# Hybrid layer: gated recurrence, paged attention, feed-forward for prompt and decode

A Trainium2 kernel in Tile, and a series of changes to it. Each change is traced through the code, then its result is given.

The kernel runs one layer over 512 prompt tokens and 8 decode tokens, handled as two halves of 260 columns. Weight chunks are loaded into `wraw` buffers, split into a high and a low part in `whi` and `wlo` slots, and multiplied by split activations as three matmuls per contraction step into PSUM banks. `begin` starts the loads and splits of coming units ahead of the product that needs them, and `defer` hangs further work behind a given unit. In the feed-forward part, tiles listed in `FAST` replace eight half-block products by seven, using the weight sums from `split_block` and the activation differences in `tb`. Dependencies between tiles order the engines, and `tc.issue_after` adds issue edges on a single engine.

## The inputs

The reference program's inputs, by name, type and shape:

~~~text
x_prompt: float32 [1, 512, 1024]
x_sample: float32 [8, 1, 1024]
c_prompt: float32 [1, 1024]
c_sample: float32 [8, 1024]
cache_k: float32 [1, 80, 128, 16, 64]
cache_v: float32 [1, 80, 128, 16, 64]
cache_logf: float32 [1, 80, 128, 16]
state_conv: float32 [1, 8, 3, 1024]
state_rglru: float32 [1, 8, 1024]
page_table: int32 [8, 8]
ada_w: float32 [1, 1024, 6144]
ada_b: float32 [1, 6144]
norm1_g: float32 [1, 1024]
norm2_g: float32 [1, 1024]
normf_g: float32 [1024]
w_in: float32 [1, 1024, 7184]
b_f: float32 [1, 16]
conv_w: float32 [1, 4, 1024]
conv_b: float32 [1, 1024]
rg_wr: float32 [1, 16, 64, 64]
rg_br: float32 [1, 1024]
rg_wi: float32 [1, 16, 64, 64]
rg_bi: float32 [1, 1024]
rg_lambda: float32 [1, 1024]
w_proj_a: float32 [1, 1024, 1024]
w_proj_b: float32 [1, 1024, 1024]
w_o: float32 [1, 1024, 1024]
w_ffn_in: float32 [1, 1024, 5632]
w_ffn_out: float32 [1, 2816, 1024]
~~~

## The kernel

This version passes the check below. Parts that the changes do not touch are left out, as marked.

~~~python
from contextlib import ExitStack, contextmanager, nullcontext
import numpy as np
import concourse.bass as bass
import concourse.tile as tile
from concourse import mybir
from concourse._compat import with_exitstack
F32 = mybir.dt.float32
F32R = mybir.dt.float32r
I32 = mybir.dt.int32
AF = mybir.ActivationFunctionType
ALU = mybir.AluOpType
AX = mybir.AxisListType
PSUM = bass.MemoryType.PSUM
DRAM = bass.MemoryType.DRAM
D = 1024
NP = 512
NS = 8
NT = NP + NS
H = 16
DH = 64
FF = 2816
KT = 8
NPAGE = 8
NPOOL = 80
EPS = 1e-6
HALF = NT // 2
HALVES = ((0, HALF), (HALF, NT))
COL_XR, COL_GR, COL_Q, COL_K, COL_V = 0, 1024, 2048, 3072, 4096
COL_FL, COL_GA, COL_GB = 5120, 5136, 6160
P_N1, P_N2, P_NF, P_CW, P_CB, P_BR, P_BI, P_LAM = 0, 1, 2, 3, 7, 8, 9, 10
P_AB, P_SC, P_H0, P_C = 11, 17, 41, 49
NPAR = 58
C_ID, C_ONE, C_TRI, C_S16, C_MSK, C_G, C_SEL = 0, 128, 256, 384, 400, 528, 656
NCONST = 688
def _consts():
# ... lines 36 to 45 left out
    n = np.arange(16)[None, :]
    for i, o in enumerate((0, 24)):
        w = p[:, None] % 32 - o
        c[:, C_SEL + 16 * i:C_SEL + 16 * i + 16] = (w >= 0) & (w < 8) & (w // 2 == n // 4) & (p[:, None] // 32 == n % 4)
# ... lines 50 to 54 left out
def kernel_body(ctx, tc, xT, par, gates, b_f, cst, cse, own, cache_k, cache_v, cache_lf, pt,
                      ada_w, w_in, w_pa, w_pb, w_o, w_fi, w_fo,
                      yT, kT, vT, lfT, convT, rgT):
    nc = tc.nc
    pe, act, dve, pool, sp = nc.tensor, nc.scalar, nc.vector, nc.gpsimd, nc.sync
    keep = ctx.enter_context(tc.tile_pool(name="keep", bufs=1))
    heap = ctx.enter_context(tc.tile_pool(name="heap", bufs=60))
    wp = ctx.enter_context(tc.tile_pool(name="wp", bufs=3))
    pgp = ctx.enter_context(tc.tile_pool(name="pgp", bufs=7))
    sm = ctx.enter_context(tc.tile_pool(name="sm", bufs=4))
    psp = ctx.enter_context(tc.tile_pool(name="psp", bufs=8, space=PSUM))
    drp = ctx.enter_context(tc.tile_pool(name="drp", bufs=1, space=DRAM))
    def slot(name, cols=NT, dt=F32, parts=128):
        return heap.tile([parts, cols], dt, name=name, tag="slot")
    def bank(name, parts=128, cols=512):
        return psp.tile([parts, cols], F32, name=name, tag="bank")
    def small(name, parts, cols, bufs=4):
        return sm.tile([parts, cols], F32, name=name, tag="s_" + name, bufs=bufs)
    cs = keep.tile([128, NCONST], F32, name="cs")
    prm = keep.tile([128, KT, NPAR], F32, name="prm")
# ... lines 75 to 77 left out
    def load_x():
        x.clear()
        for f in range(KT):
            t = slot("x")
            sp.dma_start(t, xT[:, f])
            x.append(t)
# ... lines 84 to 86 left out
    eps = keep.tile([128, 1], F32, name="eps")
    pool.memset(eps, EPS)
    one_col = keep.tile([128, 1], F32, name="one_col")
    pool.memset(one_col, 1.0)
    silc = keep.tile([128, KT, 32], F32, name="silc")
    pool.memset(silc, 0.0)
    act.activation(silc[:, :, 0:9], prm[:, :, P_C:P_C + 9], AF.Silu)
    mod = keep.tile([128, 6, KT, 9], F32, name="mod")
    def cols(src, c0, n=256, k0=0, nk=KT):
        return [(src, k0, nk, c0, n)]
# ... lines 97 to 106 left out
        kv = [cols(w_in, c + 128 * i, 128) for c in (COL_K, COL_V)]
        if i == 0:
            chunks.append(kv[0] + cols(w_pa, 0, 128))
            chunks += [cols(w_pa, c) for c in (128, 384, 640)]
            chunks.append(kv[1] + cols(w_pa, 896, 128))
        else:
            chunks.append(kv[0] + kv[1])
    chunks.append(cols(w_in, COL_GB + 768))
    for i in range(0, KT, 2):
        chunks.append(cols(w_pb, 128 * i))
    CH_WO = len(chunks)
    for i in range(0, KT, 2):
        chunks.append(cols(w_o, 128 * i))
    SECT = ((0, 6), (6, 12), (12, 17), (17, 22))
    PLAIN = 2
    CH_FI = len(chunks)
    for j0, j1 in SECT:
        for jt in range(j0, j1):
            chunks.append(cols(w_fi, 128 * jt, 128) + cols(w_fi, FF + 128 * jt, 128))
        for i in range(0, KT, 2):
            chunks.append(cols(w_fo, 128 * i, 256, 128 * j0, j1 - j0))
    FAST = (4, 5, 6, 7, 9, 10, 12, 13, 15, 16, 17, 18, 20)
    BLOCKS = ("A11", "A12", "S2", "S3", "S1", "A22", "S4")
    units = []
    for c, parts in enumerate(chunks):
        nk = parts[0][2]
        if parts[0][0] is w_fi and parts[0][3] // 128 in FAST:
            units += [(c, name, 4) for name in BLOCKS]
            continue
        for o in range(0, sum(p[4] for p in parts), 128):
            units.append((c, o, nk))
    U_WO = sum(len(range(0, sum(p[4] for p in c), 128)) for c in chunks[:CH_WO])
    U_FI = U_WO + KT
    U_LAST = len(units) - KT
    in_heap = set(range(U_WO + 3, U_WO + KT)) | {U_FI + 3} | set(range(U_LAST + 3, U_LAST + KT))
    raws, splits = {}, {}
    state = {"n": 0, "dma": 0, "split": 0, "load": 22, "lead": 11, "due": 0, "age": 1}
    stores = []
    def store(dst, src):
        stores.append((dst, src))
    def store_now(dst, src):
        act.dma_start(dst, src)
    def flush():
        while stores:
            sp.dma_start(*stores.pop(0))
    later = {}
    KEYS = dict(zip(range(42), (2, 2, 1, 0, 2, 2, 2, 2, 1, 1, 1, 1, 2, 2, 2, 1, 0, 1, 0, 1, 2, 2, 2, 2, 1, 1, 1, 1, 2, 2, 1, 2,
                                1, 1, 1, 2, 1, 1, 1, 1, 2, 0)))
    VALUES = (19, 21, 23, 25, 27, 29, 31, 35, 37, 39)
    LAST_POOL = 41
    def load_chunks(upto):
        while state["dma"] < len(chunks) and state["dma"] <= upto:
            c = state["dma"]
            raw = wp.tile([128, KT, 256], F32, name="wraw", tag="wraw", bufs=2)
# ... lines 161 to 168 left out
    def held(m):
        return tc.issue_after(after[m].ins) if m in after else nullcontext()
    def split_upto(n):
        while state["split"] < len(units) and state["split"] <= n:
# ... lines 173 to 182 left out
            for k0 in range(0, nk, step):
# ... lines 184 to 187 left out
                else:
                    hi = wp.tile([128, KT, 128], F32R, name="whi", tag="whi", bufs=3)
                    lo = wp.tile([128, KT, 128], F32R, name="wlo", tag="wlo", bufs=3)
                src = raw[:, k0:k1, o:o + 128]
                state["act"] = act.copy(hi[:, :k1 - k0], src)
                with held(m):
                    state["last"] = dve.tensor_tensor(lo[:, :k1 - k0], src, hi[:, :k1 - k0].bitcast(F32), ALU.subtract)
                his += [hi[:, k] for k in range(k1 - k0)]
# ... lines 196 to 198 left out
    def split_block(raw, name):
        if name == "A11":
            a11, a12, a21, a22 = (raw[:, k:k + 4, o:o + 128] for o in (0, 128) for k in (0, 4))
            s12, s34 = (pgp.tile([128, 8, 128], F32, name="ws", tag="pg") for _ in range(2))
            s1, s2, s3, s4 = s12[:, :4], s12[:, 4:], s34[:, :4], s34[:, 4:]
            blocks.update(A11=a11, A12=a12, A22=a22, S1=s1, S2=s2, S3=s3, S4=s4)
            pool.tensor_tensor(s1, a21, a22, ALU.add)
            pool.tensor_tensor(s2, s1, a11, ALU.subtract)
# ... lines 207 to 210 left out
        t = wp.tile([128, KT, 128], F32R, name="wb", tag=state["tag"], bufs=3)
# ... lines 212 to 214 left out
    def reach(n, last, time):
        while n < last:
            time -= 1.34 if isinstance(units[n + 1][1], str) else 0.67 * units[n + 1][2]
            if time < 0:
                break
            n += 1
        return n
    def defer(k, fn):
        later.setdefault(state["n"] + k, []).append(fn)
    def begin(last=None):
        n = state["n"]
        state["n"] += 1
        last = len(units) - 1 if last is None else last
        if n < 42:
            tick(KEYS[n], n in VALUES)
        load_chunks(units[reach(n, last, state["load"])][0])
        split_upto(reach(n, last, state["lead"]))
        flush()
        return n
    def half_product(n, j, a, out):
        hi, lo = splits[n]
        nk = units[n][2]
        t0, t1 = HALVES[j]
        for k in range(nk):
            ah, al = a(k, j) if callable(a) else (v[:, t0:t1] for v in a[k])
            for m, (wt, at) in enumerate(((hi, ah), (lo, ah), (hi, al))):
                state["mm"] = pe.matmul(out[:, :HALF], lhsT=wt[k], rhs=at, start=k == 0 and m == 0,
                                        stop=k == nk - 1 and m == 2)
    def run_later(n):
        for fn in later.pop(n, []):
            fn()
    @contextmanager
    def in_place():
        with tc.issue_after(state["mm"].ins), tc.issue_after(state["last"].ins), tc.issue_after(state["act"].ins):
            yield
    def product(name, a, evac, mid=None):
        n = begin()
        for j in range(2):
            b = bank(f"{name}_{j}")
            half_product(n, j, a, b)
            evac(j, b[:, :HALF])
            if j == 0 and mid is not None:
                mid()
        run_later(n)
    def to(t, fn):
        def evac(j, b):
            t0, t1 = HALVES[j]
            fn(t[:, t0:t1], b)
        return evac
    def split(name, raw, scale=None):
        hi = slot(name + "h", dt=F32R)
        lo = slot(name + "l", dt=F32R)
        if scale is None:
            act.copy(hi, raw)
            dve.tensor_tensor(lo, raw, hi.bitcast(F32), ALU.subtract)
        else:
            act.activation(hi, raw, AF.Copy, scale=scale)
            dve.scalar_tensor_tensor(lo, raw, scale, hi.bitcast(F32), ALU.mult, ALU.subtract)
        return hi, lo
    ada_acc = {}
    ada_raw = {}
    def ada_load(which, kq):
        if kq >= KT:
            return
        for g2 in range(2):
            raw = pgp.tile([128, 2, 512], F32, name="araw", tag="pg")
            c0 = which * 2048 + g2 * 1024
            sp.dma_start(raw, ada_w[kq * 128:kq * 128 + 128, c0:c0 + 1024].rearrange("p (g c) -> p g c", g=2))
            ada_raw.setdefault((which, kq), []).append(raw)
    def ada_piece(which, kq):
        if kq == 0:
            ada_acc[which] = bank(f"ada{which}")
        acc = ada_acc[which]
        if (which, kq) not in ada_raw:
            ada_load(which, kq)
        for g2, raw in enumerate(ada_raw.pop((which, kq))):
            for gg in range(2):
                g = 2 * g2 + gg
                pe.matmul(acc[32 * g:32 * g + 32, :], lhsT=silc[:, kq], rhs=raw[:, gg],
                          start=kq == 0, stop=kq == KT - 1, tile_position=(0, 32 * g))
    def ada_copy(which):
        sb = slot("adas", 512)
        act.copy(sb, ada_acc[which])
        ada_acc[which] = sb
    def ada_end(which):
        sb = ada_acc.pop(which)
        tp = bank(f"adat{which}")
        for b in range(4):
            pe.transpose(tp[:, b * 128:b * 128 + 128], sb[:, b * 128:b * 128 + 128], ident)
        tv = tp.rearrange("p (b g c) -> p b g c", b=4, g=4)
        for i in range(2):
            for hf in range(2):
                dve.tensor_tensor(
                    mod[:, which * 2 + i, 4 * hf:4 * hf + 4, :], tv[:, :, 2 * i + hf, 0:9],
                    prm[:, 4 * hf:4 * hf + 4, P_AB + which * 2 + i:P_AB + which * 2 + i + 1].to_broadcast([128, 4, 9]),
                    ALU.add)
    def sum_squares(name, f, acc, src, j, eng=dve):
        t0, t1 = HALVES[j]
        if f == 0:
            act.activation(acc[:, t0:t1], src[:, t0:t1], AF.Square)
        else:
            q_ = heap.tile([128, HALF], F32, name=name, tag="slot")
            act.activation(q_, src[:, t0:t1], AF.Square)
            eng.tensor_tensor(acc[:, t0:t1], acc[:, t0:t1], q_, ALU.add)
    def rstd_half(name, ssum, r, j, more=()):
        t0, t1 = HALVES[j]
        ps = bank(f"{name}_{j}")
        parts = [ssum[:, t0:t1], *more]
        for n, q_ in enumerate(parts):
            pe.matmul(ps[:, :HALF], lhsT=ones, rhs=q_, start=n == 0, stop=n == len(parts) - 1)
        act.activation(r[:, t0:t1], ps[:, :HALF], AF.Sqrt, bias=eps, scale=1.0 / D)
        dve.reciprocal(r[:, t0:t1], r[:, t0:t1])
    def amplitude(name, scl, g):
        amp = keep.tile([128, KT, 9], F32, name=name + "amp")
        dve.scalar_tensor_tensor(amp, mod[:, scl], 1.0, prm[:, :, g:g + 1].to_broadcast([128, KT, 9]),
                                 ALU.add, ALU.mult)
        return amp
    def modulate(t, f, amp, shf, j):
        e_ = HALF if j == 0 else NP
        t0 = 0 if j == 0 else HALF
        if j == 1:
            pool.tensor_tensor(t[:, NP:], t[:, NP:], amp[:, f, 1:9], ALU.mult)
            pool.tensor_tensor(t[:, NP:], t[:, NP:], mod[:, shf, f, 1:9], ALU.add)
        dve.tensor_scalar(t[:, t0:e_], t[:, t0:e_], amp[:, f, 0:1], mod[:, shf, f, 0:1], ALU.mult, ALU.add)
    ptb = keep.tile([1, NS * NPAGE], I32, name="ptb")
    sp.dma_start(ptb, pt.rearrange("a b -> (a b)")[None, :])
    idx = keep.tile([NS * NPAGE, 1], I32, name="idx")
    sp.dma_start(idx, pt.rearrange("a (b c) -> (a b) c", c=1))
    lfp = []
    def past_load():
        t = wp.tile([NS * NPAGE, 2048], F32, name="lfp", tag="wraw", bufs=2)
        pool.indirect_dma_start(out=t, out_offset=None, in_=cache_lf,
                                in_offset=bass.IndirectOffsetOnAxis(ap=idx[:, 0:1], axis=0),
                                bounds_check=NPOOL - 1)
        lfp.append(t.rearrange("p (k h) -> p h k", h=H))
    lks = []
    suf = []
    def past_turn(b):
        tp = bank(f"lft{b}")
        for n in range(8):
            pe.transpose(tp[:, 64 * n:64 * n + 64], lfp[0][:, 8 * b + n], ident[:64, :64])
        lk = slot("lk", 512)
        act.copy(lk, tp)
# ... lines 358 to 365 left out
    def past_sums(b):
        lk, after = lks[b]
        sf = bank(f"suf{b}")
        pe.matmul(sf, lhsT=cs[:, C_TRI:C_TRI + 128], rhs=lk, start=True, stop=False)
        pe.matmul(sf, lhsT=ones, rhs=after, start=False, stop=True)
        t = slot("suf", 512)
        act.copy(t, sf)
        suf.append(t)
# ... lines 374 to 376 left out
    amp1 = keep.tile([128, KT, 9], F32, name="n1amp")
    def first_mod(fh, acc, kqs):
        for kq in kqs:
            raw = pgp.tile([128, 2, 512], F32, name="araw", tag="pg")
            sp.dma_start(raw, ada_w[kq * 128:kq * 128 + 128, :2048].rearrange("p (v c) -> p v c", v=2)
                         [:, :, 512 * fh:512 * fh + 512])
            for g in range(4):
                pe.matmul(acc[32 * g:32 * g + 32, :256], lhsT=silc[:, kq],
                          rhs=raw[:, g // 2, 256 * (g % 2):256 * (g % 2) + 256],
                          start=kq == 0, stop=kq == KT - 1, tile_position=(0, 32 * g))
# ... lines 387 to 412 left out
    def q_weights(fh, raw, ko, i):
        sp.dma_start(raw[:, ko:ko + 4], w_in[512 * fh:512 * fh + 512, COL_Q + 128 * i:COL_Q + 128 * i + 256]
                     .rearrange("(k p) c -> p k c", p=128))
        hi = wp.tile([128, 4, 256], F32R, name="whi", tag="whi", bufs=3)
        lo = wp.tile([128, 4, 256], F32R, name="wlo", tag="wlo", bufs=3)
# ... lines 418 to 424 left out
    def q_matmuls(fh, i, j, k, b):
        hi, lo = qw[fh, i][k]
        ah, al = h[4 * fh + k]
        t0, t1 = HALVES[j]
        for m, (wt, at) in enumerate(((hi, ah), (lo, ah), (hi, al))):
            state["mm"] = pe.matmul(b[:, :HALF], lhsT=wt, rhs=at[:, t0:t1], start=k == 0 and m == 0,
                                    stop=k == 3 and m == 2)
    def wraw():
        return wp.tile([128, KT, 256], F32, name="wraw", tag="wraw", bufs=2)
# ... lines 434 to 497 left out
    qtd = drp.tile([NS, D], F32, name="qtd")
    fld = drp.tile([H, NT], F32, name="fld")
    lfd = drp.tile([H, NT], F32, name="lfd")
    ftd = drp.tile([H, NP], F32, name="ftd")
    mtd = drp.tile([128, 2], F32, name="mtd")
    mb = keep.tile([H, 2, NS], F32, name="mb")
    bf = keep.tile([H, 1], F32, name="bf")
    sp.dma_start(bf, b_f)
    lf = keep.tile([H, NT], F32, name="lf")
    LC = H * NT // 128
    flat = lambda a: a.rearrange("h t -> (h t)").rearrange("(p c) -> p c", p=128)
    def forget_logits():
# ... lines 510 to 514 left out
        for j, (t0, t1) in enumerate(HALVES):
# ... lines 516 to 520 left out
            act.copy(part[:, t0:t1], b[:2 * H, :HALF])
        def close():
            for j, (t0, t1) in enumerate(HALVES):
                b = bank(f"pfs{j}")
                pe.matmul(b[:H, :HALF], lhsT=cs[:2 * H, C_S16:C_S16 + H], rhs=part[:, t0:t1], start=True, stop=True)
                act.activation(fl[:, t0:t1], b[:H, :HALF], AF.Identity, bias=bf)
            sp.dma_start(fld, fl)
# ... lines 528 to 539 left out
    def sum_forget():
        sp.dma_start(lf, lfd)
        fcs = slot("fcs", NP, parts=H)
        dve.tensor_tensor_scan(fcs, one_col[:H].to_broadcast([H, NP]), lf[:, :NP], 0.0, ALU.mult, ALU.add)
        sp.dma_start(ftd, fcs)
    cl = keep.tile([128, KT], F32, name="cl")
    cneg = keep.tile([128, KT], F32, name="cneg")
# ... lines 547 to 556 left out
    S = []
    loads = {pool: [], sp: []}
    def page_load(cache, s, j, pg=None, c0=0, c1=D):
        if pg is None:
            pg = pgp.tile([128, D], F32, name="pg", tag="pg")
# ... lines 562 to 570 left out
    S = []
    summed = [0] * 4
    def key_halves(s, j, half):
        if not S:
            S.extend(slot("S", 512) for _ in range(2))
        pg = pgp.tile([128, 2, 512], F32, name="pg", tag="pg")
# ... lines 577 to 583 left out
    def key_page(s, j, half=None):
        if half is not None:
            return key_halves(s, j, half)
        if j == 0:
            t = pgp.tile([128, D], F32, name="qb", tag="pg")
# ... lines 589 to 592 left out
    def key_sums():
        for p in pend:
            p[0] += 1
        while pend and pend[0][0] >= (state["age"] if state["n"] < 43 else 1000):
            key_sum()
# ... lines 598 to 614 left out
    def key_pages(n):
        for _ in range(n):
            if keys_todo:
                key_page(*keys_todo.pop(0))
# ... lines 619 to 636 left out
    def past_softmax(r):
        L = S[r // 2][:, 256 * (r % 2):256 * (r % 2) + 256]
# ... lines 639 to 673 left out
    pvm = keep.tile([128, 512], F32, name="pvm")
    sp.dma_start(pvm, own[0])
    pvt = keep.tile([128, KT * NS], F32, name="pvt")
# ... lines 677 to 696 left out
    def fold_values(r, dr):
        ps = bank(f"pvs{r}")
        pe.matmul(ps[:, :16], lhsT=dr[:, :128], rhs=cs[:, C_SEL:C_SEL + 16], start=True, stop=True)
        act.copy(pvt.rearrange("p (h c s) -> p c s h", h=2, c=4)[:, :, 2 * r:2 * r + 2],
                 ps[:, :16].rearrange("p (c s h) -> p c s h", c=4, s=2))
    values_todo = [(r, j) for r in range(4) for j in range(NPAGE)]
    ahead = []
    def value_pages():
        if values_todo and not ahead and (pw[values_todo[0][0]] is not None or chains):
            r, j = values_todo[0]
            ahead.append([page_load(cache_v, 2 * r + a, j) for a in range(2)])
    def some_values(n):
        done = 0
        while done < n and values_todo and pw[values_todo[0][0]] is not None:
            value_pages()
            sample_values(*values_todo.pop(0))
            value_pages()
            done += 1
        return done
    qtp = []
    qd = drp.tile([KT, 128, NT], F32, name="qd")
    q8 = keep.tile([128, KT * NS], F32, name="q8")
    def q_done(i, t):
        pool.tensor_copy(q8[:, NS * i:NS * i + NS], t[:, NP:])
        sp.dma_start(qd[i], t)
        pe.transpose(qtp[i // 4][:, 128 * (i % 4):128 * (i % 4) + 128], t[:, NP:], ident)
        if i % 4 == 3:
            q_samples(i // 4)
    def q_samples(b):
        t = slot("qt", 512, parts=NS)
        act.activation(t, qtp[b], AF.Copy, scale=DH ** -0.5)
        store_now(qtd[:, 512 * b:512 * b + 512], t)
    conv_past = keep.tile([128, KT, NS], F32, name="conv_past")
    def past_conv():
        t = slot("cvp", KT * 24).rearrange("p (k s n) -> p k s n", k=KT, s=NS)
        for i in range(KT):
            dve.tensor_tensor(t[:, i], prm[:, i, P_SC:P_SC + 24].rearrange("p (s n) -> p s n", n=3),
                              prm[:, i, P_CW:P_CW + 3].unsqueeze(1).to_broadcast([128, NS, 3]), ALU.mult)
        dve.tensor_reduce(conv_past, t, AX.X, ALU.add)
    gws = {}
    gate_raw = {}
    def gate_load(i):
        gate_raw[i] = slot("gw", 256)
        sp.dma_start(gate_raw[i], gates[i])
    def gate_split(i):
        gr = gate_raw.pop(i)
        gw = gws[i] = slot("gws", 512, F32R)
        act.copy(gw[:, :256], gr)
        dve.tensor_tensor(gw[:, 256:], gr, gw[:, :256].bitcast(F32), ALU.subtract)
# ... lines 746 to 792 left out
    conv_tail = keep.tile([128, KT, 11], F32, name="conv_tail")
    rg_out = keep.tile([128, KT, 9], F32, name="rg_out")
    g = [None] * KT
    lru = {}
    def conv(i):
        xr, xc = slot("xr"), slot("xc")
        def evac(j, b):
            t0, t1 = HALVES[j]
            act.copy(xr[:, t0:t1], b)
            act.activation(xc[:, t0:t1], b, AF.Identity, scale=cw[3], bias=prm[:, i, P_CB:P_CB + 1])
# ... lines 803 to 809 left out
        lru[i] = {"xc": xc}
        def close():
            lru[i].update(xs=split("xc", xc), gw=gws.pop(i))
        defer(0, close)
    def lru_gates(i):
        L = lru[i]
# ... lines 816 to 828 left out
    def lru_exp(i):
        L = lru[i]
# ... lines 831 to 837 left out
    def lru_root(i):
        L = lru[i]
        act.activation(L["th"], L["th"], AF.Sqrt)
        act.copy(L["th"][:, 0:1], one_col)
    def lru_scan(i):
        L = lru[i]
        u, a, hh = L["th"], L["a"], L["gate"][1]
        dve.tensor_tensor(u, u, L["xc"], ALU.mult)
        dve.tensor_tensor_scan(hh[:, :NP], a[:, :NP], u[:, :NP], 0.0, ALU.mult, ALU.add)
        dve.tensor_tensor(hh[:, NP:], a[:, NP:], prm[:, i, P_H0:P_H0 + NS], ALU.mult)
        dve.tensor_tensor(hh[:, NP:], hh[:, NP:], u[:, NP:], ALU.add)
    def lru_mul(i):
        L = lru[i]
        hh = L["gate"][1]
        dve.tensor_tensor(L["ge"], hh, L["ge"], ALU.mult)
    def lru_g(i):
        L = lru.pop(i)
        g[i] = split("g", L["ge"])
        act.copy(rg_out[:, i], L["gate"][1][:, NP - 1:])
    def gelu(i):
        ge = slot("ge")
        lru[i]["ge"] = ge
        product(f"gr{i}", h, to(ge, lambda t, b: act.activation(t, b, AF.Gelu_apprx_tanh)))
    def both(fn, i):
        fn(i)
        fn(i + 1)
    tA = [None] * KT
    tAd = drp.tile([KT, 128, NT], F32, name="tAd")
    sBd = drp.tile([KT, 128, NT], F32, name="sBd")
    def gate_b(i, mid=None):
        t = slot("sB")
        product(f"gb{i}", h, to(t, lambda t, b: act.activation(t, b, AF.Sigmoid)), mid)
        store_now(sBd[i], t)
    def gate_a(i):
        t = slot("tA")
        product(f"ga{i}", h, to(t, lambda t, b: act.activation(t, b, AF.Sigmoid)))
        tA[i] = t
    def branch_a(i):
        product(f"pa{i}", g, to(tA[i], lambda t, b: dve.tensor_tensor(t, b, t, ALU.mult)))
        store(tAd[i], tA[i])
# ... lines 878 to 936 left out
    qk8 = keep.tile([128, KT * NS], F32, name="qk8")
    v8 = keep.tile([128, KT * NS], F32, name="v8")
    msk = cs[:, C_MSK:C_MSK + 128]
    HEADS = (slice(0, DH), slice(DH, 2 * DH))
# ... lines 941 to 959 left out
    def q_load(i):
        kvs[i]["qr"] = slot("qA", NP), slot("qB", NP)
        for a, pr in enumerate(HEADS):
            for to_ in HEADS:
                sp.dma_start(kvs[i]["qr"][a][to_], qd[i, pr, :NP])
# ... lines 965 to 973 left out
    def v_product(i, mid=None):
        t = slot("vt")
        product(f"v{i}", h, to(t, act.copy), mid)
        kvs[i]["vt"] = t
        pool.tensor_copy(v8[:, NS * i:NS * i + NS], t[:, NP:])
        store_now(vT[128 * i:128 * i + 128, :], t)
# ... lines 980 to 1007 left out
    def scores(i, blocks):
        ks = kvs[i]["k"]
        qq, ql = kvs[i]["q"]
        mus = small("mu", 128, 12, 4).rearrange("p (c b a) -> p c b a", c=3, b=2)
        for b in blocks:
            n = 128 * b
            for a, pr in enumerate(HEADS):
                hd = 2 * i + a
                if b == 0:
# ... lines 1017 to 1019 left out
                sc = bank(f"sc{hd}_{b}")
                pe.matmul(sc[:, :n + 128], lhsT=qq[a][:, n:n + 128], rhs=ks[a][:, :n + 128], start=True, stop=False)
                pe.matmul(sc[:, :n + 128], lhsT=ql[a][:, n:n + 128], rhs=ks[a][:, :n + 128], start=False, stop=True)
                p = pts[hd][b]
                mu = mus[:, :, b - blocks[0], a]
                ins = p[:, :n + 128], sc[:, :n + 128]
                if b == 1:
                    ins = [t.rearrange("p (b c) -> p b c", b=2) for t in ins]
                dve.tensor_tensor_reduce(ins[0], fbs[hd][b], ins[1], 1.0, 3.0e38, ALU.add, ALU.min, mu[:, 0:1])
                act.activation(p[:, :n + 128], p[:, :n + 128], AF.Exp, bias=mu[:, 0:1], scale=-1.0, accum_out=mu[:, 1:2])
                prob[hd].append((p, mu))
        dve.reciprocal(mus[:, 2], mus[:, 1])
        for b in blocks:
            for a in range(2):
                p, mu = prob[2 * i + a][b]
                (pool.tensor_scalar(p, p, mu[:, 2:3], None, ALU.mult) if a and i + 1 < KT else act.activation(p, p, AF.Copy, scale=mu[:, 2:3]))
    def turn(i, a):
        hd = 2 * i + a
        ps_ = [prob.pop(2 * i + n) for n in range(2)] if a else [prob[hd]]
        def flip(tp, o_, n, kb):
            for b in range(kb, 4):
                c = o_ + 128 * (b - kb)
                pe.transpose(tp[:, c:c + 128], ps_[n][b][0][:, 128 * kb:128 * kb + 128], ident)
        def take(tp, n):
            ph, pl = slot("ph", 512, F32R), slot("pl", 512, F32R)
            act.copy(ph, tp)
            dve.tensor_tensor(pl, tp, ph.bitcast(F32), ALU.subtract)
            return ph, pl
# ... lines 1048 to 1062 left out
    def values(i):
        oh, ol = o[i] = slot("oh", dt=F32R), slot("ol", dt=F32R)
        side = slot("side", NP)
        for a, pr in enumerate(HEADS):
            po = bank(f"po{2 * i + a}")
            parts = pts.pop(2 * i + a)
            for kb in range(4):
                n = 512 - 128 * kb
                pair, o_ = parts[kb]
                for m in range(2):
                    pe.matmul(po[:, 128 * kb:], lhsT=kvs[i]["v"][kb // 2][:, kb % 2, 128 * a:128 * a + 128],
                              rhs=pair[m][:, o_:o_ + n], start=kb == 0 and m == 0, stop=kb == 3 and m == 1)
            act.copy(oh[pr, :NP], po[pr])
            act.copy(side[pr], po[HEADS[1 - a]])
# ... lines 1077 to 1079 left out
    ex = keep.tile([H, 2, NS], F32, name="ex")
    em = slot("em", 128 + KT, parts=H)
    exd = slot("exd", KT * 2 * NS, parts=H).rearrange("h (f c s) -> h f c s", f=KT, c=2)
    def join_weights():
        sn = bank("sn", H, NS)
        for f in range(KT):
            pe.matmul(sn, lhsT=cs[:, C_G + H * f:C_G + H * f + H], rhs=qk8[:, NS * f:NS * f + NS],
                      start=f == 0, stop=f == KT - 1)
        mp = small("mp", H, NS, 1)
        mm = small("mm", H, NS, 1)
        sx = small("sx", H, NS, 1)
        dve.tensor_scalar(sx, sn, DH ** -0.5, None, ALU.mult)
        dve.tensor_tensor(mp, mb[:, 0], lf[:, NP:], ALU.add)
        dve.tensor_tensor(mm, mp, sx, ALU.max)
        dve.tensor_tensor(mp, mp, mm, ALU.subtract)
        dve.tensor_tensor(sx, sx, mm, ALU.subtract)
        act.activation(ex[:, 0], mp, AF.Exp)
        act.activation(ex[:, 1], sx, AF.Exp)
        dve.tensor_tensor(mm, mb[:, 1], ex[:, 0], ALU.mult)
        dve.tensor_tensor(mm, mm, ex[:, 1], ALU.add)
        dve.reciprocal(mm, mm)
        dve.tensor_tensor(ex, ex, mm.unsqueeze(1).to_broadcast([H, 2, NS]), ALU.mult)
        for f in range(KT):
            dve.tensor_scalar(exd[:, f], ex, em[:, 128 + f:129 + f], None, ALU.mult)
    xw = slot("xw", KT * 2 * NS)
    def spread_weights():
        xp = bank("xp")
        pe.matmul(xp[:, :128], lhsT=em[:, :128], rhs=exd.rearrange("h f c s -> h (f c s)"), start=True, stop=True)
        act.copy(xw, xp[:, :128])
    gts = {}
    def merge_load(i):
        t, u = slot("sB"), slot("tA")
        sp.dma_start(t, sBd[i])
        sp.dma_start(u, tAd[i])
        gts[i] = t, u
    def join_values():
        xv = xw.rearrange("p (f c s) -> p f c s", f=KT, c=2)
        o8 = small("o8", 128, KT * NS, 1)
        o8v, pvv, v8v = (t.rearrange("p (f s) -> p f s", f=KT) for t in (o8, pvt, v8))
        dve.tensor_tensor(o8v, pvv, xv[:, :, 0], ALU.mult)
# ... lines 1120 to 1137 left out
    VALUES_AT = [(1, 1, 0, 1)] * 4 + [(1, 1, 0, 0)] + [(1, 1, 0, 1)] * 2 + [(1, 1, 0, 0)]
    KEYS_AT = [(0, 0, 2, 0)] * 3 + [(0, 0, 0, 0)] * 5
    def at(i, part):
        tick(KEYS_AT[i][part], VALUES_AT[i][part])
        flush()
    for i in range(KT):
        last = i + 1 == KT
        def mid_a():
            v_tokens(i)
            if last:
                turn(i, 0)
            at(i, 0)
            if last:
                with in_place():
                    join_weights()
        def mid_b():
            if not last:
                turn(i, 1)
            if not last:
                scores(i + 1, (0, 1))
            at(i, 2)
        if not last:
            q_split(i + 1)
# ... lines 1161 to 1169 left out
        turn(i, 1 if last else 0)
        at(i, 1)
        if i + 2 < KT:
            q_load(i + 2)
# ... lines 1174 to 1177 left out
        if not last:
            scores(i + 1, (2, 3))
            at(i, 3)
        else:
            some_values(32)
# ... lines 1183 to 1187 left out
    def join():
        assert not values_todo and not chains
        fold_values(*pv.pop("todo"))
        join_values()
    mix = [None] * KT
    def merge(i):
        t, u = gts.pop(i)
        product(f"pb{i}", o, to(t, lambda t, b: dve.tensor_tensor(t, b, t, ALU.mult)), join if i == 0 else None)
        dve.tensor_tensor(t, t, u, ALU.add)
        mix[i] = split("mix", t)
    ADA2 = [(0,), (), (1,), (), (2,), (), (3,), (), (4,), (5,), (6,), (7,), (), (), (), ()]
    for i in range(KT):
        if i == 6:
            load_x()
        if i + 1 < KT:
            merge_load(i + 1)
        merge(i)
        for n in ADA2[i]:
            ada_piece(2, n)
    amp2 = []
    def residual(f, ps, gate, j):
        if j == 0:
            dve.scalar_tensor_tensor(x[f][:, :HALF], ps[:, :HALF], mod[:, gate, f, 0:1], x[f][:, :HALF],
                                     ALU.mult, ALU.add)
            return
        n = NP - HALF
        dve.scalar_tensor_tensor(x[f][:, HALF:NP], ps[:, :n], mod[:, gate, f, 0:1], x[f][:, HALF:NP],
                                 ALU.mult, ALU.add)
        t = small("rs", 128, NS)
        dve.tensor_tensor(t, ps[:, n:HALF], mod[:, gate, f, 1:9], ALU.mult)
        dve.tensor_tensor(x[f][:, NP:], x[f][:, NP:], t, ALU.add)
    ss2, r2 = slot("ss2"), slot("r2")
    h2 = []
    h2raw = []
    ON_ACT = (1, 3, 5, 7)
    def h2_half(j):
        t0, t1 = HALVES[j]
        e_ = min(t1, NP)
        for f in range(KT):
            if j == 0:
                h2.append((slot("h2h", dt=F32R), slot("h2l", dt=F32R)))
                if f % 2 == 0:
                    pair = pgp.tile([128, 2, NT], F32, name="h2r", tag="pg")
                    h2raw.extend((pair[:, 0], pair[:, 1]))
            t = h2raw[f]
            hi, lo = h2[f]
            (dve if j else pool).tensor_tensor(t[:, t0:t1], x[f][:, t0:t1], r2[:, t0:t1], ALU.mult)
            a_, b_ = amp2[0][:, f], mod[:, 3, f]
            act.activation(hi[:, t0:e_], t[:, t0:e_], AF.Identity, scale=a_[:, 0:1], bias=b_[:, 0:1])
            if j:
                pool.tensor_tensor(t[:, NP:], t[:, NP:], a_[:, 1:9], ALU.mult)
                pool.tensor_tensor(t[:, NP:], t[:, NP:], b_[:, 1:9], ALU.add)
            if j and f in ON_ACT:
                act.activation(t[:, t0:e_], t[:, t0:e_], AF.Identity, scale=a_[:, 0:1], bias=b_[:, 0:1])
            else:
# ... lines 1243 to 1245 left out
            dve.tensor_tensor(lo[:, t0:t1], t[:, t0:t1], hi[:, t0:t1].bitcast(F32), ALU.subtract)
    def split_part(dst, src, part=slice(None)):
        hi, lo = dst
        act.copy(hi[:, part], src)
        dve.tensor_tensor(lo[:, part], src, hi[:, part].bitcast(F32), ALU.subtract)
    def by_halves(name, a, done, between):
        u = state["n"]
        for j in range(2):
            for i in range(KT):
                if j == 0:
                    begin(u + KT - 1)
                b = bank(f"{name}{i}_{j}")
                half_product(u + i, j, a, b)
                done(i, j, b)
                if j == 1 and i == 0:
                    between(0)
                if j == 1 and i < 4 and u + KT < len(units):
                    load_chunks(units[u + KT + i][0])
                    split_upto(u + KT + i)
    def wo_done(i, j, b):
        for n in ADA2[KT + i] if j == 0 else ():
            ada_piece(2, n)
            if n == KT - 1:
                ada_copy(2)
        if i == 6 and j == 0:
            ada_end(2)
            amp2.append(amplitude("n2", 4, P_N2))
        residual(i, b, 2, j)
        sum_squares("sq2", i, ss2, x[i], j, pool if i < 6 else dve)
    def wo_between(j):
        rstd_half("r2", ss2, r2, j)
        h2_half(j)
    by_halves("wo", mix, wo_done, wo_between)
    def swish(b, t, j):
        t0, t1 = HALVES[j]
        state["silu"] = act.activation(t[:, t0:t1], b[:, :HALF], AF.Silu)
    def times_up(b, t, j):
        t0, t1 = HALVES[j]
        dve.tensor_tensor(t[:, t0:t1], b[:, :HALF], t[:, t0:t1], ALU.mult)
    tail = []
    def on_pool(f, j):
        return j == 0 or f in (1, 3, 5)
    def fo_done(i, j, b):
        residual(i, b, 5, j)
        if j == 0 or i < 6:
            sum_squares("sq3", i, tail[0], x[i], j, pool if i < 5 else dve)
        else:
            q_ = heap.tile([128, HALF], F32, name="sq3", tag="slot")
            act.activation(q_, x[i][:, HALF:], AF.Square)
            squares.append(q_)
        if on_pool(i, j):
            t0, t1 = HALVES[j]
            act.activation(x[i][:, t0:t1], x[i][:, t0:t1], AF.Copy, scale=prm[:, i, P_NF:P_NF + 1])
    squares = []
    def fo_between(j):
        r3 = tail[1]
        t0, t1 = HALVES[j]
# ... lines 1303 to 1305 left out
        else:
            ps = bank("r3_1")
            parts = [tail[0][:, t0:t1], *squares]
            for n, q_ in enumerate(parts):
                pe.matmul(ps[:, :HALF], lhsT=ones, rhs=q_, start=n == 0, stop=n == len(parts) - 1)
            act.activation(r, ps[:, :HALF], AF.Sqrt, bias=eps, scale=1.0 / D)
            rp = bank("r3p")[:, :HALF]
            dve.reciprocal(rp, r)
            act.copy(r, rp)
        for f0, f1 in ((0, 2), (2, 5), (5, 8)) if j == 0 else ((0, 2), (2, 4), (4, 6), (6, 8)):
            y = pgp.tile([128, 3, HALF], F32, name="y", tag="pg")
# ... lines 1317 to 1322 left out
            sp.dma_start(yT[128 * f0:128 * f1, t0:t1].rearrange("(f p) t -> p f t", p=128), y[:, :f1 - f0])
    def pair_out():
        return slot("ach", dt=F32R), slot("acl", dt=F32R)
    def ffn_tile(jt):
        t, out = slot("sw"), pair_out()
        product(f"fig{jt}", h2, lambda j, b: swish(b, t, j))
        def up(j, b):
            t0, t1 = HALVES[j]
            times_up(b, t, j)
            split_part(out, t[:, t0:t1], slice(t0, t1))
        product(f"fiu{jt}", h2, up)
        return out
    L_, R_ = slice(0, HALF), slice(HALF, NT)
    tb, traw = [], []
    def h2_blocks(k):
        b1, b2 = h2raw[k], h2raw[k + 4]
        u, w = slot("u"), slot("w")
        pool.tensor_tensor(u[:, L_], b1[:, R_], b1[:, L_], ALU.subtract)
        pool.tensor_tensor(w[:, L_], b2[:, R_], u[:, L_], ALU.subtract)
        pool.tensor_tensor(w[:, R_], b2[:, R_], b1[:, R_], ALU.subtract)
        pool.tensor_tensor(u[:, R_], b2[:, L_], w[:, L_], ALU.subtract)
        traw.append((u, w))
    def split_blocks(k0):
        with tc.issue_after(state["silu"].ins):
            for k in range(k0, k0 + 2):
                u, w = traw[k]
                tb.append((split("tu", u), split("tw", w)))
    def h2_block(name, k):
        pair, part = {"A11": (h2[k], L_), "A12": (h2[k + 4], L_), "S4": (h2[k + 4], R_), "S1": (tb[k][0], L_),
                      "S2": (tb[k][1], L_), "S3": (tb[k][1], R_), "A22": (tb[k][0], R_)}[name]
        return [t[:, part] for t in pair]
    def fast_tile(jt):
        t, v, w, out = slot("sw"), slot("v"), slot("w"), pair_out()
        add = lambda o_, a_, b_: dve.tensor_tensor(o_, b_, a_, ALU.add)
        def close(j, part):
            dve.tensor_tensor(t[:, part], t[:, part], w[:, part], ALU.mult)
            split_part(out, t[:, part], part)
        for name in BLOCKS:
            n = begin()
            b = bank(f"fi{jt}_{name}")[:, :HALF]
            hi, lo = splits[n]
            for k in range(4):
                ah, al = h2_block(name, k)
                for m, (wt, at) in enumerate(((hi, ah), (lo, ah), (hi, al))):
                    state["mm"] = pe.matmul(b, lhsT=wt[k], rhs=at, start=k == 0 and m == 0, stop=k == 3 and m == 2)
            if name == "A11":
                act.copy(w[:, R_], b)
            elif name == "A12":
                add(t[:, L_], w[:, R_], b)
                act.activation(t[:, L_], t[:, L_], AF.Silu)
            elif name == "S2":
                add(v[:, L_], w[:, R_], b)
            elif name == "S3":
                add(w[:, L_], v[:, L_], b)
            elif name == "S1":
                add(w[:, R_], w[:, L_], b)
                add(v[:, R_], v[:, L_], b)
            elif name == "A22":
                add(w[:, L_], w[:, L_], b)
                close(0, L_)
            else:
                add(t[:, R_], v[:, R_], b)
                act.activation(t[:, R_], t[:, R_], AF.Silu)
                close(1, R_)
            run_later(n)
        return out
    for sec, (j0, j1) in enumerate(SECT):
        ac = []
        if j0 == 0:
            ts = [slot("sw") for _ in range(PLAIN)]
            ready = []
            u = state["n"]
            for j in range(2):
                for m in range(2 * PLAIN):
                    if j == 0:
                        begin(u + 3)
                    b = bank(f"fi{m}_{j}")
                    half_product(u + m, j, h2, b)
                    ready.append((times_up if m % 2 else swish, b, ts[m // 2], j))
                    if j == 0 and m == 0:
                        rstd_half("r2", ss2, r2, 1)
                    if j or m:
                        for fn, *args in ready:
                            fn(*args)
                        ready.clear()
                    if j == 0 and m == 0:
                        h2_half(1)
                    first = u + 2 * PLAIN
                    if j == 0:
                        load_chunks(units[first + m][0])
                    elif m:
                        split_upto(first + m - 1)
            for t in ts:
                out = pair_out()
                split_part(out, t)
                ac.append(out)
        for jt in range(max(j0, PLAIN), j1):
            if jt == PLAIN:
                for k in range(4):
                    h2_blocks(k)
                defer(0, lambda: split_blocks(0))
                defer(1, lambda: split_blocks(2))
            ac.append((fast_tile if jt in FAST else ffn_tile)(jt))
        if j1 == FF // 128:
            tail += [slot("ss3"), slot("r3")]
# ... lines 1428 to 1432 left out
_OUTS = [("yT", (D, NT)), ("kT", (D, NT)), ("vT", (D, NT)), ("lfT", (H, NT)),
         ("convT", (128, KT, 27)), ("rgT", (128, KT, 9))]
def _layout(inp):
# ... lines 1436 to 1441 left out
    gates = np.zeros((KT, 128, 2, 2, DH), np.float32)
    for n, w in enumerate((f("rg_wr")[0], f("rg_wi")[0])):
        for b in range(H):
            a = b % 2
# ... lines 1446 to 1460 left out
def kernel(**inputs):
# ... lines 1462 to 1465 left out
    for name, a in _layout(inputs).items():
        a = np.ascontiguousarray(a)
        arrays[f"in_{name}_dram"] = a
        args.append(nc.dram_tensor(f"in_{name}_dram", a.shape, mybir.dt.from_np(a.dtype), kind="ExternalInput").ap())
    for name, shape in _OUTS:
        args.append(nc.dram_tensor(f"out_{name}_dram", shape, F32, kind="ExternalOutput").ap())
    with tile.TileContext(nc) as tc:
        kernel_body(tc, *args)
    r = _run(nc, [arrays], core_ids=[0]).results[0]
# ... lines 1475 to 1488 left out
~~~

## The check

Each version is built for the chip and then run in the instruction-level simulator with its race detector on. The run must end, and the outputs must be finite and agree with the reference within bounds. A version can fail by a data race (a PSUM bank conflict among them), a semaphore race, a deadlock, NaN or inf, wrong values, a read of memory that it has not written, or a refusal by the build. The simulator fills memory that was never written with NaN and refuses most reads of bytes that still belong to an earlier tile. Tile gives a tile its slot at its first write; tiles of one tag take their slots in the order in which the code first writes them, while other ready work may be reordered; a deadlock over slots is found when the kernel is built.

## Change 1, to the kernel above

~~~diff
--- before.py
+++ after.py
@@ -125,8 +125,8 @@
             chunks.append(cols(w_fi, 128 * jt, 128) + cols(w_fi, FF + 128 * jt, 128))
         for i in range(0, KT, 2):
             chunks.append(cols(w_fo, 128 * i, 256, 128 * j0, j1 - j0))
-    FAST = (4, 5, 6, 7, 9, 10, 12, 13, 15, 16, 17, 18, 20)
-    BLOCKS = ("A11", "A12", "S2", "S3", "S1", "A22", "S4")
+    FAST = tuple(range(3, 22))
+    BLOCKS = ("A11", "S2", "S3", "S1", "A12", "A22", "S4")
     units = []
     for c, parts in enumerate(chunks):
         nk = parts[0][2]
@@ -1211,10 +1211,10 @@
                                      ALU.mult, ALU.add)
             return
         n = NP - HALF
+        t = small("rs", 128, NS)
+        dve.tensor_tensor(t, ps[:, n:HALF], mod[:, gate, f, 1:9], ALU.mult)
         dve.scalar_tensor_tensor(x[f][:, HALF:NP], ps[:, :n], mod[:, gate, f, 0:1], x[f][:, HALF:NP],
                                  ALU.mult, ALU.add)
-        t = small("rs", 128, NS)
-        dve.tensor_tensor(t, ps[:, n:HALF], mod[:, gate, f, 1:9], ALU.mult)
         dve.tensor_tensor(x[f][:, NP:], x[f][:, NP:], t, ALU.add)
     ss2, r2 = slot("ss2"), slot("r2")
     h2 = []
@@ -1352,38 +1352,38 @@
                       "S2": (tb[k][1], L_), "S3": (tb[k][1], R_), "A22": (tb[k][0], R_)}[name]
         return [t[:, part] for t in pair]
     def fast_tile(jt):
-        t, v, w, out = slot("sw"), slot("v"), slot("w"), pair_out()
+        sw, cp, u2, out = slot("sw"), slot("cp"), slot("u2", HALF), pair_out()
+        X, Y, W, Z = (bank(f"fi{jt}{n}")[:, :HALF] for n in "xywz")
+        into = {"A11": X, "S2": Y, "S3": W, "S1": Z, "A12": X, "A22": W, "S4": Z}
         add = lambda o_, a_, b_: dve.tensor_tensor(o_, b_, a_, ALU.add)
-        def close(j, part):
-            dve.tensor_tensor(t[:, part], t[:, part], w[:, part], ALU.mult)
-            split_part(out, t[:, part], part)
-        for name in BLOCKS:
+        def close(b, part):
+            dve.tensor_tensor(b, b, sw[:, part], ALU.mult)
+            split_part(out, b, part)
+        for m_, name in enumerate(BLOCKS):
             n = begin()
-            b = bank(f"fi{jt}_{name}")[:, :HALF]
             hi, lo = splits[n]
             for k in range(4):
                 ah, al = h2_block(name, k)
                 for m, (wt, at) in enumerate(((hi, ah), (lo, ah), (hi, al))):
-                    state["mm"] = pe.matmul(b, lhsT=wt[k], rhs=at, start=k == 0 and m == 0, stop=k == 3 and m == 2)
+                    state["mm"] = pe.matmul(into[name], lhsT=wt[k], rhs=at, start=m_ < 4 and k == 0 and m == 0,
+                                            stop=k == 3 and m == 2, skip_group_check=m_ > 3)
             if name == "A11":
-                act.copy(w[:, R_], b)
+                act.copy(cp[:, L_], X)
+            elif name == "S2":
+                add(u2, cp[:, L_], Y)
+            elif name == "S3":
+                add(W, u2, W)
+            elif name == "S1":
+                act.copy(cp[:, R_], Z)
+                add(Z, u2, Z)
+                add(Y, cp[:, R_], W)
             elif name == "A12":
-                add(t[:, L_], w[:, R_], b)
-                act.activation(t[:, L_], t[:, L_], AF.Silu)
-            elif name == "S2":
-                add(v[:, L_], w[:, R_], b)
-            elif name == "S3":
-                add(w[:, L_], v[:, L_], b)
-            elif name == "S1":
-                add(w[:, R_], w[:, L_], b)
-                add(v[:, R_], v[:, L_], b)
+                act.activation(sw[:, L_], X, AF.Silu)
             elif name == "A22":
-                add(w[:, L_], w[:, L_], b)
-                close(0, L_)
-            else:
-                add(t[:, R_], v[:, R_], b)
-                act.activation(t[:, R_], t[:, R_], AF.Silu)
-                close(1, R_)
+                close(W, L_)
+            elif name == "S4":
+                act.activation(sw[:, R_], Z, AF.Silu)
+                close(Y, R_)
             run_later(n)
         return out
     for sec, (j0, j1) in enumerate(SECT):
~~~

The change runs tiles 3 to 21 as fast tiles, reorders BLOCKS, moves the "rs" product earlier in residual, and keeps fast_tile's sums in banks X, Y, W and Z. Two things are to be checked: whether each start=False matmul adds onto the intended contents of X, W and Z, and whether split_blocks can fill tb before tile 3's S2 without waiting on weight slots which that block must free.

`into` sends A11 and A12 to X, S2 to Y, S3 and A22 to W, S1 and S4 to Z. In the new BLOCKS the first four entries are A11, S2, S3, S1, so `start=m_ < 4 and k == 0 and m == 0` opens each bank once. Until A12, X is only read, by `act.copy(cp[:, L_], X)`. Until A22, W holds S3's product plus `u2`; until S4, Z holds S1's product plus `u2`. The Trainium skill, "PSUM — Partial Sum Buffer", says that vector writes leave the written-bits alone, so the later blocks add onto these contents. Y takes W plus `cp[:, R_]` before A22 changes W.

When tile 2's second unit begins, the lead of 11 at 1.34 per block splits eight blocks ahead, more than three "whi" and three "wlo" slots hold. Both deferred calls queue only behind `state["silu"]`, set by `swish` on tile 2's gate product, whose matmuls read `h2`. The copies into tu and tw are then ready and may pass the stalled weight copy. `tb` fills, and S2's matmuls release their slot.

Verdict: it passes the check.

Result: the version passed the check.

## Change 2, on top of change 1

~~~diff
--- before.py
+++ after.py
@@ -125,8 +125,8 @@
             chunks.append(cols(w_fi, 128 * jt, 128) + cols(w_fi, FF + 128 * jt, 128))
         for i in range(0, KT, 2):
             chunks.append(cols(w_fo, 128 * i, 256, 128 * j0, j1 - j0))
-    FAST = tuple(range(3, 22))
-    BLOCKS = ("A11", "S2", "S3", "S1", "A12", "A22", "S4")
+    FAST = (4, 5, 6, 7, 9, 10, 12, 13, 15, 16, 17, 18, 20)
+    BLOCKS = ("A11", "A12", "S2", "S3", "S1", "A22", "S4")
     units = []
     for c, parts in enumerate(chunks):
         nk = parts[0][2]
~~~

The change restores the shorter FAST tuple and the BLOCKS order with A12 second, leaving the bank-accumulating fast_tile as it is. Two things are to be checked: whether split_blocks has filled tb before the first fast tile reads it, and whether start=m_ < 4 opens each of X, Y, W and Z exactly once, at the first block that into sends there.

FAST now begins at 4, so tiles 2 and 3 go through `ffn_tile`, which reads only `h2`. `split_blocks(0)` and `split_blocks(2)` are deferred to tile 2's two units, and `run_later` runs both there, so `tb` has its four entries before tile 4.

`enumerate(BLOCKS)` now numbers A11, A12, S2, S3, S1 as 0 to 4. Index 4 is S1, the first block that `into` sends to Z, and `start=m_ < 4 and ...` is False for all twelve of its matmuls. Z gets its slot at that first write, from eight recycled banks. Earlier products wrote the same `[:, :HALF]` columns, and by the Trainium skill, "PSUM — Partial Sum Buffer", their written-bits are still set. S1's first matmul therefore adds onto, and so reads, bytes of an earlier tile. A chip would add the stale sums too.

A second fault comes earlier: A12, index 1, opens X again and discards A11's product. It only makes wrong numbers, which are compared after the run, whereas the read in Z is refused while running.

Verdict: it reads memory that it has not written, or goes out of bounds.

Result: the version read memory that it had not written, or went out of bounds.

~~~text
RuntimeError: Attempt to read data for psum tensor fi4z_10300 (id: 396) accessed memory that's potentially conflicting with
  - fiu2_1_10101 (line 70, id: 388)
~~~

## Change 3, to the kernel above

~~~diff
--- before.py
+++ after.py
@@ -1278,7 +1278,7 @@
     by_halves("wo", mix, wo_done, wo_between)
     def swish(b, t, j):
         t0, t1 = HALVES[j]
-        state["silu"] = act.activation(t[:, t0:t1], b[:, :HALF], AF.Silu)
+        act.activation(t[:, t0:t1], b[:, :HALF], AF.Silu)
     def times_up(b, t, j):
         t0, t1 = HALVES[j]
         dve.tensor_tensor(t[:, t0:t1], b[:, :HALF], t[:, t0:t1], ALU.mult)
@@ -1343,7 +1343,7 @@
         pool.tensor_tensor(u[:, R_], b2[:, L_], w[:, L_], ALU.subtract)
         traw.append((u, w))
     def split_blocks(k0):
-        with tc.issue_after(state["silu"].ins):
+        with in_place():
             for k in range(k0, k0 + 2):
                 u, w = traw[k]
                 tb.append((split("tu", u), split("tw", w)))
~~~

The change stops recording the activation of swish in state["silu"] and has split_blocks queue its instructions through in_place(). Two things are to be checked: whether every remaining use of state is served without the "silu" entry, and whether the weight splits in state["last"] and state["act"], when split_blocks runs, can complete without waiting on a matmul that needs tb.

`swish` still runs `act.activation(t[:, t0:t1], b[:, :HALF], AF.Silu)`; only its handle is no longer kept. The initial `state` has no "silu" key, and the reader `tc.issue_after(state["silu"].ins)` leaves in the same diff. `in_place()` reads "mm", "last" and "act", which `half_product` and the weight splits set long before tile 2. No lookup misses.

Tiles 2 and 3 are plain here, and each of their units costs 0.67 * 8 = 5.36. From tile 2's gate unit the lead of 11 reaches two units, to tile 3's gate unit; from tile 2's up unit it reaches tile 3's up unit. The remaining 0.28 does not pay the 1.34 for tile 4's A11, so no block split is recorded at either call. With three "whi" and three "wlo" slots, the split for tile 3's up unit waits for the slots of tile 2's gate unit, whose matmuls read `h2`. The block traces only copies and subtractions, so the matmul edge binds none of them. `tb` fills before tile 4 reads it.

Verdict: it passes the check.

Result: the version passed the check.

## Change 4, to the kernel above

~~~diff
--- before.py
+++ after.py
@@ -125,8 +125,8 @@
             chunks.append(cols(w_fi, 128 * jt, 128) + cols(w_fi, FF + 128 * jt, 128))
         for i in range(0, KT, 2):
             chunks.append(cols(w_fo, 128 * i, 256, 128 * j0, j1 - j0))
-    FAST = (4, 5, 6, 7, 9, 10, 12, 13, 15, 16, 17, 18, 20)
-    BLOCKS = ("A11", "A12", "S2", "S3", "S1", "A22", "S4")
+    FAST = tuple(range(3, 22))
+    BLOCKS = ("A11", "S2", "S3", "S1", "A12", "A22", "S4")
     units = []
     for c, parts in enumerate(chunks):
         nk = parts[0][2]
@@ -1211,10 +1211,10 @@
                                      ALU.mult, ALU.add)
             return
         n = NP - HALF
+        t = small("rs", 128, NS)
+        dve.tensor_tensor(t, ps[:, n:HALF], mod[:, gate, f, 1:9], ALU.mult)
         dve.scalar_tensor_tensor(x[f][:, HALF:NP], ps[:, :n], mod[:, gate, f, 0:1], x[f][:, HALF:NP],
                                  ALU.mult, ALU.add)
-        t = small("rs", 128, NS)
-        dve.tensor_tensor(t, ps[:, n:HALF], mod[:, gate, f, 1:9], ALU.mult)
         dve.tensor_tensor(x[f][:, NP:], x[f][:, NP:], t, ALU.add)
     ss2, r2 = slot("ss2"), slot("r2")
     h2 = []
~~~

The change extends FAST to tiles 3 to 21, moves A12 behind S1 in BLOCKS, and computes the "rs" product earlier in residual, leaving fast_tile unchanged. Two things are to be checked: whether tb is filled before tile 3's S2 block reads it, and whether every partial sum in t, v and w, w[:, R_] included, still holds the value its reader expects under the new order.

Tile 2 is still plain, and `defer(0, ...)` and `defer(1, ...)` hang `split_blocks(0)` and `split_blocks(2)` on its two units. `run_later` runs both inside `ffn_tile`, so `tb` has four entries when tile 3's S2 is traced, and the data dependency makes the matmuls wait for the splits.

`fast_tile` stores A11's product with `act.copy(w[:, R_], b)`. S2 reads it for `v[:, L_]`, and S3 puts `v[:, L_]` plus its product into `w[:, L_]`. S1 then runs `add(w[:, R_], w[:, L_], b)`, which replaces A11's product by the finished right half of the up projection. A12 is now fifth, after S1, and its line is unchanged: `add(t[:, L_], w[:, R_], b)`. It should form A11's product plus A12's, but it adds A12's product to that up projection.

The tracked dependency fixes this order, so the Silu of `t[:, L_]` takes the wrong sum in each of the 19 fast tiles. `close(0, L_)` passes it to the output projection, and `yT` is wrong in the first 260 columns. The moved "rs" product touches separate columns and is harmless.

Verdict: it gives wrong values.

Result: the version gave wrong values.

~~~text
output 0 (1, 512, 1024): relative error 6.328e-01 (under 2e-2 is asked for); farthest at (0, 107, 910): -9.229578971862793 for 2.284855842590332
output 1 (8, 1, 1024): relative error 5.611e-06 (under 2e-2 is asked for); farthest at (4, 0, 471): 1.4156858921051025 for 1.4156423807144165
output 2 (1, 1, 512, 16, 64): relative error 2.387e-06 (under 2e-2 is asked for); farthest at (0, 0, 143, 2, 56): 5.010635852813721 for 5.0106635093688965
output 3 (1, 1, 512, 16, 64): relative error 2.378e-06 (under 2e-2 is asked for); farthest at (0, 0, 295, 4, 39): -3.605112314224243 for -3.6051430702209473
output 4 (1, 1, 512, 16): relative error 3.544e-06 (under 2e-2 is asked for); farthest at (0, 0, 272, 6): -0.9720184206962585 for -0.9720306396484375
[cut]
~~~
